# A change to a kernel

A Trainium2 kernel in Tile. Each change is traced through the code before it is run; then its result is given, and at the end why.

## The inputs

From the reference program:

~~~python
D_MODEL = 1024
BATCH = 1
SEQ = 1024
DEPTH = 1
ATT_HEADS = 8
HEAD_DIM = 64
ATT_WIDTH = ATT_HEADS * HEAD_DIM
CONV_GROUPS = 8
CONV_WIDTH = D_MODEL - ATT_WIDTH
CONV_K = 3
FFN_CONV_K = 3
D_FF = 2816
Q_BLOCK = 128
RMS_EPS = 1e-6
IN_COLS = 3 * ATT_WIDTH + 3 * CONV_WIDTH + 2 * D_MODEL
IN_SPLITS = (ATT_WIDTH, 2 * ATT_WIDTH, 3 * ATT_WIDTH,
             3 * ATT_WIDTH + CONV_WIDTH, 3 * ATT_WIDTH + 2 * CONV_WIDTH,
             3 * ATT_WIDTH + 3 * CONV_WIDTH, 3 * ATT_WIDTH + 3 * CONV_WIDTH + D_MODEL)
kernel_name = "hybrid_stickbreak_shortconv_convffn"
_drawn_inputs = setup_inputs
def setup_inputs(seed: int = 0) -> dict:
    key = jax.random.key(seed)
    ks = jax.random.split(key, 14)
    f32 = jnp.float32
    def nrm(k, shape, fan_in):
        return jax.random.normal(k, shape, f32) * (fan_in ** -0.5)
    def gain(k):
        return 1.0 + 0.05 * jax.random.normal(k, (DEPTH, D_MODEL), f32)
    return {
        "x": jax.random.normal(ks[0], (BATCH, SEQ, D_MODEL), f32),
        "norm_mix_pre": gain(ks[1]),
        "w_in": nrm(ks[2], (DEPTH, D_MODEL, IN_COLS), D_MODEL),
        "conv_mix_w": nrm(ks[3], (DEPTH, CONV_K, CONV_WIDTH), CONV_K),
        "w_att_branch": nrm(ks[4], (DEPTH, ATT_WIDTH, D_MODEL), ATT_WIDTH),
        "w_conv_branch": nrm(ks[5], (DEPTH, CONV_WIDTH, D_MODEL), CONV_WIDTH),
        "w_out": nrm(ks[6], (DEPTH, D_MODEL, D_MODEL), D_MODEL),
        "norm_mix_post": gain(ks[7]),
        "norm_ffn_pre": gain(ks[8]),
        "w_up": nrm(ks[9], (DEPTH, D_MODEL, 2 * D_FF), D_MODEL),
        "conv_ffn_w": nrm(ks[10], (DEPTH, FFN_CONV_K, 2 * D_FF), FFN_CONV_K),
        "w_down": nrm(ks[11], (DEPTH, D_FF, D_MODEL), D_FF),
        "norm_ffn_post": gain(ks[12]),
    }
def setup_inputs(seed=0):
    import zlib
    import numpy as np
    out = dict(_drawn_inputs(seed))
    spreads = {}
    factors = {}
    for name, (base, spread) in spreads.items():
        noise = np.random.default_rng([zlib.crc32(name.encode()), seed]).standard_normal(out[name].shape)
        drawn = base * np.exp(spread * noise) if base else spread * noise
        out[name] = __import__('jax').numpy.asarray(drawn.astype(out[name].dtype))
    for name, factor in factors.items():
        out[name] = (out[name] * factor).astype(out[name].dtype)
    return out
~~~

## The kernel

This version passes the check below. Parts that the changes do not touch are left out, as marked.

~~~python
from contextlib import ExitStack
import concourse.bass as bass
import concourse.tile as tile
from concourse import mybir
from concourse.bass import ds
from concourse.masks import make_identity
F16 = mybir.dt.float16
BF16 = mybir.dt.bfloat16
F32 = mybir.dt.float32
I32 = mybir.dt.int32
AF = mybir.ActivationFunctionType
ALU = mybir.AluOpType
AX = mybir.AxisListType
P = 128
T = 1024
D = 1024
KD = D // P
NH = 512
FF = 2816
NFF = FF // P
EPS = 1e-6
GROUPS = (2, 4, 4, 4, 4, 4)
KH = KD // 2
ENGINES = {mybir.EngineType.PE, mybir.EngineType.Activation, mybir.EngineType.DVE, mybir.EngineType.SP}
PASSES = ((0, 0), (0, 1), (1, 0))
class Layer:
    def __init__(self, tc, a):
        self.tc, self.nc, self.a = tc, tc.nc, a
    def slot(self, shape, dt, name):
        return self.slab.tile(shape, dt, tag="s", name=name)
    def small(self, name, w=8, keep=False):
        if keep:
            return self.const.tile([P, w], F32, tag=f"k_{name}", name=name, bufs=1)
        return self.smp.tile([P, w], F32, tag="sm", name=name)
    def junk(self, name):
        return self.junkp.tile([P, D], BF16, tag="junk", name=name)
    def sumsq(self, src, acc, name, w=D):
        self.nc.scalar.activation(self.junk(f"jk_{name}")[:, :w], src, AF.Square, accum_out=acc)
    def scale_of(self, sm, n, keep=False, slack=0):
        return self.scale_pow(*self.scale_mm(*self.scale_sum(sm, n, keep)), slack)
    def scale_sum(self, sm, n, keep=False):
# ... lines 42 to 56 left out
        ps = pool.tile(shape, F32, tag=tag, name=f"pr{self.nsc}")
        self.nc.tensor.matmul(ps[:, 0:1], self.ones, rb, start=True, stop=True)
        return r, ps
    def scale_pow(self, r, ps, slack=0):
# ... lines 61 to 68 left out
    def split(self, dst, src, s, name):
        self.nc.scalar.activation(dst[:, 0, :], src, AF.Copy, scale=s)
        self.nc.vector.scalar_tensor_tensor(dst[:, 1, :], src, s, dst[:, 0, :], ALU.mult, ALU.subtract)
    def mul(self, out, x, y):
        self.nc.vector.tensor_tensor(out, x, y, ALU.mult)
    def wfetch(self, name, srcs, pools=None, after=None):
        nc = self.nc
        ws, wst = (pools or (self.ws, "ws", self.wh, "wh"))[:2]
        sm = self.small(f"sm_{name}", w=8)
        st = []
        for i, src in enumerate(srcs):
# ... lines 80 to 86 left out
    def wsplit(self, name, sm, st, pools=None):
        nc = self.nc
        wh, wht = (pools or (self.ws, "ws", self.wh, "wh"))[2:]
        s, inv = self.scale_of(sm, len(st), keep=len(st) > 1)
        out = []
        for i, t in enumerate(st):
            w = wh.tile([P, 2, D], F16, tag=wht, name=f"wh_{name}_{i}")
            if name[:2] in self.pool_split:
                nc.gpsimd.tensor_scalar(t, t, s, 0.0, ALU.mult, ALU.add)
                nc.scalar.activation(w[:, 0, :], t, AF.Copy)
                nc.gpsimd.tensor_tensor(w[:, 1, :], t, w[:, 0, :], ALU.subtract)
            else:
                self.split(w, t, s, f"{name}_{i}")
            out.append(w)
        return out, inv
# ... lines 102 to 128 left out
    def plan_two(self, steps, names, at, when=None):
        nc = self.nc
        src = [dict(self.wseq)[n][0] for n in names]
# ... lines 132 to 135 left out
            h[i] = self.ws.tile([P, D], F32, tag="ws", name=f"ws_{names[i]}")
# ... lines 137 to 153 left out
        def high(i):
            w = self.wh.tile([P, 2, D], F16, tag="wh", name=f"wh_{names[i]}")
            nc.scalar.activation(w[:, 0, :], h[i], AF.Copy, scale=h["r"][:, 2 + i:3 + i])
            self.wdone[names[i]] = [w], h["r"][:, 4 + i:5 + i]
        def low(i):
            w = self.wdone[names[i]][0][0]
            nc.vector.scalar_tensor_tensor(w[:, 1, :], h[i], h["r"][:, 2 + i:3 + i], w[:, 0, :],
                                           ALU.mult, ALU.subtract)
# ... lines 162 to 165 left out
    def rstd_of(self, src, name):
        nc = self.nc
        sm = self.small(f"r_{name}", w=8)
        self.sumsq(src, sm[:, 0:1], f"n_{name}")
        return self.rstd(sm)
    def rstd(self, sm):
        nc = self.nc
        nc.vector.tensor_scalar(sm[:, 1:2], sm[:, 0:1], 1.0 / D, EPS, ALU.mult, ALU.add)
        nc.gpsimd.tensor_tensor(sm[:, 2:3], sm[:, 1:2], self.neghalf, ALU.pow)
        return sm[:, 2:3]
    def gain_scale(self, g, name, slack=0):
        nc = self.nc
        sm = self.small(f"g_{name}", keep=True)
# ... lines 179 to 185 left out
    def to_hT(self, hT, xn, s, tt, pool, tag, name):
        nc = self.nc
        pt = pool.tile([P, KD, P], F32, tag=tag, name=f"pt_{name}")
        for k in range(KD):
            nc.tensor.transpose(pt[:, k, :], xn[:, ds(k * P, P)], self.ident)
        hi = hT[:, 0, :, ds(tt * P, P)]
        nc.scalar.activation(hi, pt, AF.Copy, scale=s)
# ... lines 193 to 203 left out
    def build(self):
        tc, nc, a = self.tc, self.nc, self.a
        win, wv, wup = a["w_in_nt"], a["w_v"], a["w_up_nt"]
        seq = [("v", [wv[i] for i in range(4)])]
# ... lines 208 to 225 left out
        with ExitStack() as top:
# ... lines 227 to 230 left out
            self.ws = top.enter_context(tc.tile_pool(name="wsp", bufs=4))
            self.wh = top.enter_context(tc.tile_pool(name="whp", bufs=8))
            self.hp = top.enter_context(tc.tile_pool(name="hp", bufs=1))
            self.o16p = top.enter_context(tc.tile_pool(name="o16p", bufs=4))
# ... lines 235 to 237 left out
            self.ident = c.tile([P, P], F32, tag="ident", name="ident")
# ... lines 239 to 245 left out
            self.neghalf = c.tile([P, 1], F32, tag="neghalf", name="neghalf")
# ... lines 247 to 260 left out
    def mixer(self, mid):
        tc, nc, a = self.tc, self.nc, self.a
        hT = self.hp.tile([P, 2, KD, T], F16, tag="hT", name="hT")
        with ExitStack() as ph1:
# ... lines 265 to 271 left out
            pat = pha.enter_context(tc.tile_pool(name="pat", bufs=1, space=bass.MemoryType.PSUM))
            gb = self.slot([P, D], F32, "g_pre")
            xt, xr_, hs, wv = {}, {}, {}, []
# ... lines 275 to 320 left out
            def norm_turn(tt):
                pt = pat.tile([P, 2, NH], F32, tag="z", name=f"pt_pre{tt}", bufs=2)
                pt = pt.rearrange("p two (k t) -> p (two k) t", t=P)
# ... lines 324 to 329 left out
            def keep_busy(n):
                pw = pat.tile([P, NH], F32, tag="o", name="pw", bufs=1)
# ... lines 332 to 339 left out
            for i in range(4):
                rv.append(self.o16p.tile([P, D], F32, tag="o16", name=f"ws_v_{i}"))
# ... lines 342 to 344 left out
            wv += [self.wh.tile([P, 2, D], F16, tag="wh", name=f"wh_v_{i}") for i in range(4)]
# ... lines 346 to 395 left out
            def v_products(tt, q, ks):
                hi, wi = q
# ... lines 398 to 415 left out
            low = norm_turn(1)
# ... lines 417 to 427 left out
            low = norm_turn(2)
# ... lines 429 to 450 left out
            sgn = self.small("sgn", w=32, keep=True)
            smy = self.small("smy", w=16, keep=True)
            ys = {}
# ... lines 454 to 456 left out
            def qk_tile(j, which):
                w, inv = self.wdone[f"{which}{j}"]
# ... lines 459 to 462 left out
                for c in range(2):
# ... lines 464 to 467 left out
                    sl = ds(c * NH, NH)
# ... lines 469 to 478 left out
            def conv_tile(j):
# ... lines 480 to 482 left out
                for n, which in enumerate(("cc", "cx", "cb")):
                    w, inv = self.wdone[f"{which}{j}"]
# ... lines 485 to 493 left out
                    for c in range(2):
                        ps = pm.tile([P, NH], F32, tag="pm", name=f"p{which}{j}_{c}")
                        yield from self.cm_half(w[0], hT, ps, c)
                        sl = ds(c * NH, NH)
# ... lines 498 to 524 left out
                    def f():
                        t = self.slot([P, 2, T], F16, f"p16_{j}")
                        self.split(t, pf[j], h["s"], f"p{j}")
                        acts[0].append(t)
# ... lines 529 to 531 left out
            sig = {}
            def gate0(which, bi):
                w, inv = self.wdone[f"{which}0"]
# ... lines 535 to 541 left out
            def branch(bi, d, pm):
                which = ("wc", "wa")[bi]
                name = f"{which}{d // 2}"
                w, inv = self.wdone[name]
# ... lines 546 to 570 left out
            def scores(u, tt, tl):
                j, i, lo, nm = u["j"], tt, u["lo"], f"{u['nm']}{tl}"
                s = stk[j]
                W = min(NH, (i + 1) * P - lo)
# ... lines 575 to 585 left out
            def scan(t):
# ... lines 587 to 591 left out
                for h in range(2):
                    rev = R[:, h, 0:W][:, ::-1]
                    first = self.edge[:, NH - W:][:, ::-1] if u["top"] else self.zero.broadcast_to([P, W])
# ... lines 595 to 599 left out
            def weigh(t):
                W = t["W"]
# ... lines 602 to 615 left out
            def products(u):
                j, p, lo, NB = u["j"], u["p"], u["lo"], u["nb"]
                c = p // 2
                first = p % 2 == 0 and u["top"]
# ... lines 620 to 636 left out
                if p % 2 == 1 and u["end"]:
# ... lines 638 to 640 left out
                    sl = ds(c * NH, NH)
# ... lines 642 to 654 left out
            first = -56
# ... lines 656 to 677 left out
            lo_, hi_ = ds(0, NH), ds(NH, NH)
# ... lines 679 to 682 left out
            def add(out, x, y):
                nc.vector.tensor_tensor(out, x, y, ALU.add)
            def high(dst, src):
                nc.scalar.activation(dst[:, 0], src, AF.Copy)
            def low(dst, src):
                sub(dst[:, 1], src, dst[:, 0])
# ... lines 689 to 761 left out
        self.xp = self.top.enter_context(tc.tile_pool(name="xp", bufs=4))
        self.h7p = self.top.enter_context(tc.tile_pool(name="h7p", bufs=1))
        self.pz = pm = self.top.enter_context(tc.tile_pool(name="pz", bufs=8, space=bass.MemoryType.PSUM))
        self.sum_psum = (pm, [P, NH], "pm")
        m16 = []
        with ExitStack() as ph2:
            hB = self.h7p.tile([P, 2, 3, KH, NH], F16, tag="hB", name="hB")
            def plan_pair(steps, n, at):
# ... lines 770 to 787 left out
                def part(i, e):
                    ua, ug, s12 = self.praw[n][1:]
                    src = (ua, ug, s12, ua[:, hi_])[i]
                    w = h["w"][i] if i < 3 else h["w"][3][:, :, :NH]
                    if e == 0:
                        nc.scalar.activation(w[:, 0], src, AF.Copy, scale=h["s"])
                    else:
                        nc.vector.scalar_tensor_tensor(w[:, 1], src, h["s"], w[:, 0], ALU.mult, ALU.subtract)
                        if i == 0:
                            sub(ua[:, hi_], ua[:, hi_], s12[:, hi_])
                plan = [(fetch, 0), (lambda: squares(0), 10), (lambda: squares(1), 12), (done, 12), (total, 17),
                        (lambda: self.pair_sums(n), 22), (across, 30), (power, 31)]
                plan += [(lambda i=i, e=e: part(i, e), 32 + 4 * i + 3 * e) for i in range(4) for e in range(2)]
                for f, g in plan:
                    steps.setdefault(at + g, []).append(f)
            def branches(*ds_):
                for d in ds_:
                    for _ in branch(1, d, pm):
                        pass
            def merge_m(d):
                for which, yw in (("gc", "wc"), ("ga", "wa")):
                    y = ys[yw, d]
                    nc.vector.tensor_tensor(y, y, sig[which, d], ALU.mult)
                m = ys["wa", d]
                nc.vector.tensor_tensor(m, m, ys["wc", d], ALU.add)
                return m
            def split_m(d, m):
                t = self.o16p.tile([P, 2, T], F16, tag="o16", name=f"m16_{d}") if d < 4 else \
                    self.slot([P, 2, T], F16, f"m16_{d}")
                self.split(t, m, s_m, f"m{d}")
                m16.append(t)
            self.inv_h = inv_h
            ms = []
            def gated(which, yw):
                y = ys[yw, 0]
                nc.vector.tensor_tensor(y, y, sig[which, 0], ALU.mult)
            def merged():
                add(ys["wa", 0], ys["wa", 0], ys["wc", 0])
                ms.append(ys["wa", 0])
            later = [(branch(0, d, pm), 8) for d in range(4, 8)] + [(branch(1, d, pm), 8) for d in range(6)]
            place(block_halves(0), [n_fill + g for g in (4, 5, 7, 9)])
            place(block_sums(1), [n_fill + g for g in (8, 10, 12, 14, 17)])
            place(block_halves(1), [n_fill + g for g in (14, 16, 19, 21)])
            place(late_blocks(0), [n_fill + g for g in (52, 54, 56, 58, 58, 60, 62, 64, 66)])
            plan_pair(steps, "g1", n_fill + 22)
            steps.setdefault(n_fill + 3, []).append(lambda: gated("gc", "wc"))
            steps.setdefault(n_fill + 45, []).append(lambda: gated("ga", "wa"))
            steps.setdefault(n_fill + 47, []).append(merged)
            with tc.manual_schedule(engines=ENGINES):
                for g, n in later:
                    for _ in range(n):
                        for f in steps.pop(state["done"], ()):
                            f()
                        next(g)
                        state["done"] += 1
                    next(g, None)
            assert not steps, sorted(steps)
            self.pair_fetch("g2")
# ... lines 846 to 852 stand in the diff
                p = gp[d]
                p.prod(1)
                if d > 1:
                    gp[d - 1].prod(4)
                if 1 < d < 7:
                    self.pair_split(f"g{d + 1}")
                    self.pair_fetch(f"g{d + 2}" if d < 6 else "u0")
                if d > 1:
                    ms.append(merge_m(d - 1))
                    if d >= 4:
                        split_m(d - 1, ms[d - 1])
                p.prod(6)
                p.prod(5)
                p.prod(2)
                if d == 1:
                    self.pair_split("g2")
                    self.pair_fetch("g3")
                p.prod(7)
                p.prod(3)
                sig["gc", d], sig["ga", d] = p.ca, p.cg
                self.pair_sums(f"g{d + 2}" if d < 6 else "u0") if d < 7 else None
                if d < 3:
                    branches(5 + d)
                if d == 2:
                    nc.vector.tensor_scalar(smy, smy, 2.0, None, ALU.mult)
                    s_m, inv_m = self.scale_of(smy, 16, keep=True)
                    split_m(0, ms[0])
                    split_m(1, ms[1])
                if d == 3:
                    split_m(2, ms[2])
# ... lines 883 to 987 stand in the diff
            g = max(g for g in range(len(GROUPS)) if self.ff0[g] <= f)
            if self.ff0[g] == f:
                self.dsums[g] = self.small(f"sm_dn{g}", keep=True)
            t = self.slot([P, D], F32, f"ds{f}")
            nc.sync.dma_start(t, self.a["w_down"][f])
            self.sumsq(t, self.dsums[g][:, f - self.ff0[g]:f - self.ff0[g] + 1], f"dn{f}")
        self.dpos += n
    dpos, dsums = 0, {}
    def bank(self, name):
# ... lines 997 to 1012 stand in the diff
        s, inv = self.scale_of(sm, 2, slack=1)
        w = [self.wh.tile([P, 2, D], F16, tag="wh", name=f"wh_{n}_{i}") for i in range(4)]
        self.split(w[0], ua, s, f"{n}_0")
        hi = ds(NH, NH)
        nc.vector.tensor_tensor(ua[:, hi], ua[:, hi], s12[:, hi], ALU.subtract)
        self.split(w[1], ug, s, f"{n}_1")
        self.split(w[2], s12, s, f"{n}_2")
        self.split(w[3][:, :, :NH], ua[:, hi], s, f"{n}_3")
        self.pw[n] = w, inv
    def ffn(self):
        tc, nc, a = self.tc, self.nc, self.a
        ff0 = self.ff0
        f16, invd, yacc, draw = {}, {}, [None] * 8, self.dsums
        ng = len(GROUPS)
        def f_split(g):
            smf, ft = smfs[g], fts[g]
            s, inv = self.scale_of(smf, GROUPS[g], keep=True)
            f16[g] = []
            for n, fo in enumerate(ft):
                t = self.slot([P, 2, T], F16, f"f16_{g}_{n}")
                self.split(t, fo, s, f"f{g}_{n}")
                f16[g].append(t)
            invd[g] = inv
        def dn_split(g, wh=False):
            s, inv = self.scale_of(draw[g], GROUPS[g], keep=True)
            out = []
            for i in range(GROUPS[g]):
                t = self.ws.tile([P, D], F32, tag="ws", name=f"wd2_{g}_{i}")
                nc.sync.dma_start(t, a["w_down"][ff0[g] + i])
                w = self.wh.tile([P, 2, D], F16, tag="wh", name=f"wdh_{g}_{i}") if wh else \
                    self.slot([P, 2, D], F16, f"wdh_{g}_{i}")
                self.split(w, t, s, f"dn{g}_{i}")
                out.append(w)
            draw[g] = out, inv
        def down(g, within=None):
            w, inv = draw.pop(g)
            sm = self.small(f"sd{g}", keep=True)
            self.mul(sm[:, 0:1], invd[g], inv)
            for tt in range(8):
                yacc[tt] = (self.o16p.tile([P, D], F32, tag="o16", name=f"y{g}_{tt}") if tt < 4 else
                            self.xp.tile([P, D], F32, tag="x", name=f"y{g}_{tt}"))
# ... lines 1054 to 1060 left out
                def products(rounds, part):
                    for qs in rounds:
                        for k in range(GROUPS[g]):
                            for hi, wi in qs:
                                for n, (c0, cw) in part:
                                    nc.tensor.matmul(banks[n][:, :cw], f16[g][k][:, hi, ds(tt * P, P)],
                                                     w[k][:, wi, ds(c0, cw)], start=(hi, wi) == (0, 0) and k == 0,
                                                     stop=(hi, wi) == rounds[-1][-1] and k == GROUPS[g] - 1)
                for n in range(len(cols)):
                    banks.append(self.bank(f"pd{g}_{tt}_{n}"))
# ... lines 1071 to 1073 left out
                for n, (c0, cw) in enumerate(cols):
                    ps, sl = banks[n][:, :cw], ds(c0, cw)
# ... lines 1076 to 1085 left out
        def last_down():
            g = ng - 1
            w, inv = draw.pop(g)
# ... lines 1089 to 1092 left out
            x2, o, ss, r = {}, {}, {}, {}
            halves = [(0, NH), (NH, NH)]
# ... lines 1095 to 1097 left out
            def products(tt, qs, banks, begin, end):
                for k in range(GROUPS[g]):
                    for hi, wi in qs:
                        for ps, (c0, cw) in banks:
                            nc.tensor.matmul(ps[:, :cw], f16[g][k][:, hi, ds(tt * P, P)], w[k][:, wi, ds(c0, cw)],
                                             start=begin and (hi, wi) == qs[0] and k == 0,
                                             stop=end and (hi, wi) == qs[-1] and k == GROUPS[g] - 1)
            def summed(tt, n, ps, col):
                sl = ds(*col)
                y = yacc[tt][:, sl]
                nc.vector.scalar_tensor_tensor(y, ps[:, :col[1]], sm[:, 0:1], y, ALU.mult, ALU.add)
                nc.scalar.activation(self.junk(f"jf{tt}_{n}")[:, sl], y, AF.Square, scale=2.0 ** -5,
                                     accum_out=ss[tt][:, n:n + 1])
            def gained(tt, col):
                sl = ds(*col)
                nc.vector.tensor_tensor(o[tt][:, sl], yacc[tt][:, sl], gq[:, sl], ALU.mult)
            def root(tt, n):
                t = ss[tt]
                nc.vector.tensor_scalar(t[:, 4:5], t[:, 0:1], t[:, 1:2], EPS, ALU.add, ALU.add)
                if n > 2:
                    return
                nc.gpsimd.tensor_tensor(t[:, 5:6], t[:, 4:5], self.neghalf, ALU.pow)
                r[tt] = t[:, 5:6]
            def stored(tt, e):
                sl = ds(e * NH, NH)
                nc.vector.scalar_tensor_tensor(o[tt][:, sl], o[tt][:, sl], r[tt], x2[tt][:, sl], ALU.mult, ALU.add)
                nc.sync.dma_start(a["out"][ds(tt * P, P), sl], o[tt][:, sl])
            with tc.manual_schedule(engines=ENGINES):
                load(0)
                for tt in range(8):
# ... lines 1128 to 1164 left out
                    nc.vector.tensor_tensor(t[:, 5:6], t[:, 4:5], t[:, 2:3], ALU.add)
                    nc.gpsimd.tensor_tensor(t[:, 6:7], t[:, 5:6], self.neghalf, ALU.pow)
# ... lines 1167 to 1170 left out
        smfs = [self.small(f"sm_f{g}", keep=True) for g in range(ng)]
        fts = [[] for _ in range(ng)]
        prs = self.pairs
        def finish(f):
            g = max(g for g in range(ng) if ff0[g] <= f)
            fts[g].append(prs[f].finish(smfs[g][:, f - ff0[g]:f - ff0[g] + 1]))
        for g in range(ng):
            for n in range(GROUPS[g]):
# ... lines 1179 to 1181 left out
                if f >= 1 and not begun:
                    if f >= 2:
                        p.prod(1)
                    prs[f - 1].prod(4)
                if f >= 1 and f + 1 < NFF:
                    self.pair_split(f"u{f + 1}")
                if 1 <= f and f + 2 < NFF:
                    self.pair_fetch(f"u{f + 2}")
                if f >= 1 and not begun:
                    finish(f - 1)
                p.prod(6)
                if f >= 2:
                    p.prod(5)
                if f >= 2:
                    p.prod(2)
                p.prod(7)
                if n == 1 and g >= 1:
                    f_split(g - 1)
                    if g < ng - 1:
                        dn_split(g - 1)
                p.prod(3)
                if f == 0:
                    self.pair_sums("u2")
                if n == 1 and 1 <= g < ng - 1:
                    prs[f + 1].prod(1)
                    p.prod(4)
                    finish(f)
                    down(g - 1)
                if f >= 1 and f + 2 < NFF:
                    self.pair_sums(f"u{f + 2}")
                if n == 2:
                    self.dn_sums(GROUPS[g])
        dn_split(ng - 2)
        prs[NFF - 1].prod(4)
        finish(NFF - 1)
        dn_split(ng - 1, True)
        down(ng - 2, lambda: f_split(ng - 1))
        last_down()
class Pair:
# ... lines 1221 to 1233 stand in the diff
        bank = {1: "a", 2: "a", 5: "c", 3: "c"}.get(i, "b")
        first = i in (1, 6, 5)
        if first:
            self.ps[bank] = l.bank(f"p{self.name}{bank}")
        ps = self.ps[bank]
# ... lines 1239 to 1249 stand in the diff
    def evict(self, i, ps):
        l, nc, f = self.l, self.nc, self.name
        lo, hi = ds(0, NH), ds(NH, NH)
        if i == 1:
            self.ca, self.cg = self.out(f"ca{f}"), self.out(f"cg{f}")
            nc.scalar.activation(self.cg[:, lo], ps, AF.Copy)
        elif i == 6:
            nc.vector.tensor_tensor(self.ca[:, hi], ps, self.cg[:, lo], ALU.add)
        elif i == 5:
            self.ug = l.slot([P, T], F32, f"ug{f}")
            nc.scalar.activation(self.ug[:, lo], ps, AF.Copy)
        elif i == 2:
            self.c11(self.ca[:, lo], ps)
        elif i == 7:
            nc.vector.tensor_tensor(self.cg[:, hi], ps, self.cg[:, lo], ALU.add)
            nc.vector.tensor_tensor(self.cg[:, hi], self.cg[:, hi], self.ug[:, lo], ALU.add)
        elif i == 3:
            nc.vector.tensor_tensor(self.ca[:, hi], ps, self.ca[:, hi], ALU.add)
        else:
            nc.vector.tensor_tensor(self.cg[:, lo], ps, self.cg[:, lo], ALU.add)
class Gates(Pair):
    def out(self, name):
        return self.l.xp.tile([P, T], F32, tag="x", name=name)
    def sigmoid(self, dst, src):
        if not hasattr(self, "sc"):
            self.sc = self.l.small(f"sc_{self.name}")[:, 0:1]
            self.l.mul(self.sc, self.l.inv_h, self.inv)
        self.nc.scalar.activation(dst, src, AF.Sigmoid, scale=self.sc)
    def c11(self, dst, ps):
        self.sigmoid(dst, ps)
    def after(self, i):
        lo, hi = ds(0, NH), ds(NH, NH)
        if i in (3, 7, 4):
            t = {3: self.ca[:, hi], 7: self.cg[:, hi], 4: self.cg[:, lo]}[i]
            self.sigmoid(t, t)
class Up(Pair):
    def __init__(self, layer, f):
        super().__init__(layer, f"u{f}")
        self.f = f
    def out(self, name):
        return self.l.slot([P, T], F32, name)
    def c11(self, dst, ps):
        self.nc.scalar.activation(dst, ps, AF.Copy)
    def after(self, i):
        if i == 3:
            self.ua = self.conv(self.l.slot([P, T], F32, f"ua{self.f}"), self.ca, self.f, "a")
    def conv(self, u, c, idx, name):
        l, nc = self.l, self.nc
        sm = l.small(f"cw_{name}{self.f}")
        nc.vector.tensor_scalar(sm[:, 0:3], l.cfw[:, idx, :], self.inv, l.inv_h2, ALU.mult, ALU.mult)
        nc.scalar.activation(u, c, AF.Copy, scale=sm[:, 2:3])
        for lag in (1, 2):
            nc.vector.scalar_tensor_tensor(u[:, lag:], c[:, :T - lag], sm[:, 2 - lag:3 - lag], u[:, lag:],
                                           ALU.mult, ALU.add)
        return u
    def finish(self, acc):
        l, nc = self.l, self.nc
        ug = self.conv(self.ug, self.cg, NFF + self.f, "g")
        nc.scalar.activation(ug, ug, AF.Gelu_apprx_tanh)
        nc.vector.tensor_tensor(self.ua, ug, self.ua, ALU.mult)
        l.sumsq(self.ua, acc, f"f{self.f}")
        return self.ua
# ... lines 1312 to 1326 left out
        "wa": ytiles(np.asarray(w_att_branch)[0]),
        "wc": ytiles(np.asarray(w_conv_branch)[0]),
# ... lines 1329 to 1347 left out
~~~

## The check

Each version is built for the chip and then run in the instruction-level simulator with its race detector on. The run must end, and the outputs must be finite and agree with the reference within bounds. A version can fail by a data race, a semaphore race, a deadlock, NaN or inf, wrong values, a read of memory that it has not written, or a refusal by the build. The simulator fills memory that was never written with NaN and refuses most reads of bytes that still belong to an earlier tile. Tile gives a tile its slot at its first write; tiles of one tag take their slots in the order in which the code first writes them, while other ready work may be reordered; a deadlock over slots is found when the kernel is built.

## Change 1, to the kernel above

~~~diff
--- before.py
+++ after.py
@@ -846,7 +846,11 @@
             for f in late_blocks(1):
                 f()
             self.pair_sums("g2")
-            self.hA, self.hB = hT, hB
+            def block(i, hl, k):
+                if i in (5, 6, 7):
+                    return hB[:, hl, i - 5, k, :]
+                return hT[:, hl, k if i in (1, 4) else KH + k, lo_ if i in (1, 2) else hi_]
+            self.block = block
             gp = {d: Gates(self, f"g{d}") for d in range(1, 8)}
             wo_pools = (self.slab, "s", self.slab, "s")
             for d in range(1, 8):
@@ -883,105 +887,272 @@
                     self.dn_sums(GROUPS[0])
                 if d == 5:
                     wo_raw = self.wfetch("wo", [a["w_out"][k] for k in range(8)], wo_pools, after=ms[4])
+            s_wo, inv_wo = self.scale_of(wo_raw[0], 8, keep=True)
+            wo = []
+            def wo_split(k):
+                w = self.slot([P, 2, D], F16, f"wh_wo_{k}")
+                self.split(w, wo_raw[1][k], s_wo, f"wo_{k}")
+                wo.append(w)
+            wo_split(0)
+            wo_split(1)
+            self.pair_scale("u0")
             gp[7].prod(4)
-            wo, inv_wo = self.wsplit("wo", *wo_raw, wo_pools)
-            ms.append(merge_m(7))
-            split_m(7, ms[7])
             self.mul(sgn[:, 24:25], inv_m, inv_wo)
-        self.hA = hA = self.hp.tile([P, 2, KD, T], F16, tag="hT", name="hA")
-        self.hB = hB = self.h7p.tile([P, 2, 3, KH, NH], F16, tag="hB", name="hB2")
+            nc.vector.tensor_scalar(sgn[:, 25:26], sgn[:, 24:25], 2.0 ** -5, None, ALU.mult)
+        hA = self.hp.tile([P, 2, 2, KH, T], F16, tag="hT", name="hA")
+        hB = self.h7p.tile([P, 3, 2, KH, NH], F16, tag="hB", name="hB2")
+        def block(i, hl, k):
+            if i in (5, 6, 7):
+                return hB[:, i - 5, hl, k, :]
+            return hA[:, int(i in (2, 3)), hl, k, lo_ if i in (1, 2) else hi_]
+        self.block = block
         dram = self.top.enter_context(tc.tile_pool(name="dram", bufs=1, space=bass.MemoryType.DRAM))
         self.x2 = [dram.tile([P, D], F32, tag=f"x2_{tt}", name=f"x2d_{tt}") for tt in range(8)]
         self.yd = [dram.tile([P, D], F32, tag=f"yd_{tt}", name=f"yd_{tt}") for tt in range(8)]
-        gp = self.xp.tile([P, D], F32, tag="x", name="g_post")
-        nc.gpsimd.dma_start(gp, a["g_mix_post"].broadcast_to([P, D]))
+        gp_ = self.xp.tile([P, D], F32, tag="x", name="g_post")
+        nc.gpsimd.dma_start(gp_, a["g_mix_post"].broadcast_to([P, D]))
         gf = self.xp.tile([P, D], F32, tag="x", name="g_ffn")
         nc.gpsimd.dma_start(gf, a["g_ffn_pre"].broadcast_to([P, D]))
         s_h2, self.inv_h2 = self.gain_scale(gf, "ffn", 2)
-        def out_proj(tt):
-            xt = xr.pop(tt)
-            sm = self.small(f"r_post{tt}")
-            h = self.slot([P, D], F32, f"hn{tt}")
-            jk = self.junk(f"jk_n_post{tt}")
-            for nh in range(2):
-                ps = self.bank(f"py{tt}_{nh}")
-                sl = ds(nh * NH, NH)
-                for k in range(8):
-                    for p, (hi, wi) in enumerate(PASSES):
-                        nc.tensor.matmul(ps, m16[k][:, hi, ds(tt * P, P)], wo[k][:, wi, sl],
-                                         start=k == 0 and p == 0, stop=k == 7 and p == 2)
-                nc.scalar.activation(jk[:, sl], ps, AF.Square, scale=sgn[:, 24:25], accum_out=sm[:, 3 + nh:4 + nh])
-                nc.vector.scalar_tensor_tensor(h[:, sl], ps, sgn[:, 24:25], gp[:, sl], ALU.mult, ALU.mult)
-            nc.vector.tensor_tensor(sm[:, 0:1], sm[:, 3:4], sm[:, 4:5], ALU.add)
-            r = self.rstd(sm)
-            y = self.xp.tile([P, D], F32, tag="x", name=f"x2_{tt}")
-            nc.vector.scalar_tensor_tensor(y, h, r, xt, ALU.mult, ALU.add)
-            nc.sync.dma_start(self.x2[tt], y)
-            r2 = self.rstd_of(y, f"ffn{tt}")
-            nc.vector.scalar_tensor_tensor(h, y, r2, gf, ALU.mult, ALU.mult)
-            return h
-        def blocks(tt, h):
-            pt = [self.bank(f"pt{tt}_{e}") for e in range(2)]
-            for k in range(KD):
-                nc.tensor.transpose(pt[k // KH][:, ds((k % KH) * P, P)], h[:, ds(k * P, P)], self.ident)
-            sl = ds((tt % 4) * P, P)
-            p3 = [p.rearrange("p (k t) -> p k t", k=KH) for p in pt]
-            s2 = ds(NH + (tt % 4) * P, P)
-            b11, b21, b22, t4 = hA[:, :, :KH, sl], hA[:, :, KH:, sl], hA[:, :, KH:, s2], hA[:, :, :KH, s2]
-            t1, t2, t3 = [hB[:, :, e, :, sl] for e in range(3)]
-            if tt < 4:
-                for p, b in zip(p3, (b11, b21)):
-                    nc.scalar.activation(b[:, 0], p, AF.Copy, scale=s_h2)
-                    nc.vector.scalar_tensor_tensor(b[:, 1], p, s_h2, b[:, 0], ALU.mult, ALU.subtract)
-                return
-            tb = [self.slot([P, 2, KH, P], F32, f"tb{tt}_{e}") for e in range(2)]
-            def halves(dst, src):
-                nc.scalar.activation(dst[:, 0], src, AF.Copy)
-                nc.vector.tensor_tensor(dst[:, 1], src, dst[:, 0], ALU.subtract)
-            nc.vector.scalar_tensor_tensor(tb[0][:, 0], p3[0], s_h2, b11[:, 0], ALU.mult, ALU.subtract)
-            nc.vector.tensor_tensor(tb[0][:, 0], tb[0][:, 0], b11[:, 1], ALU.subtract)
-            halves(t1, tb[0][:, 0])
-            nc.vector.scalar_tensor_tensor(tb[0][:, 1], p3[1], s_h2, tb[0][:, 0], ALU.mult, ALU.subtract)
-            halves(t2, tb[0][:, 1])
-            hb = self.slot([P, 2, KH, P], F32, f"hb{tt}")
-            for e in range(2):
-                nc.scalar.activation(hb[:, e], p3[e], AF.Copy, scale=s_h2)
-            nc.vector.tensor_tensor(tb[1][:, 0], hb[:, 1], hb[:, 0], ALU.subtract)
-            nc.vector.tensor_tensor(tb[1][:, 1], b21[:, 0], tb[0][:, 1], ALU.subtract)
-            nc.vector.tensor_tensor(tb[1][:, 1], tb[1][:, 1], b21[:, 1], ALU.add)
-            halves(b22, hb[:, 1])
-            halves(t3, tb[1][:, 0])
-            halves(t4, tb[1][:, 1])
-        xr = {}
+        nc.vector.tensor_scalar(gf, gf, s_h2, None, ALU.mult)
+        self.pairs = {f: Up(self, f) for f in range(NFF)}
+        p0, p1 = self.pairs[0], self.pairs[1]
+        seq = (0, 4, 1, 5, 2, 6, 3, 7)
+        xr, h, sq, ps, y = {}, {}, {}, {}, {}
+        todo = []
+        def drain(n):
+            for f in todo[:n]:
+                f()
+            del todo[:n]
         def load_xr(tt):
             xr[tt] = self.ws.tile([P, D], F32, tag="ws", name=f"xr{tt}")
             nc.sync.dma_start(xr[tt], a["x"][ds(tt * P, P), :])
+        def begin(tt):
+            sq[tt] = self.small(f"r_post{tt}")
+            ps[tt] = [self.bank(f"py{tt}_{nh}") for nh in range(2)]
+        def products(tt, nh, ks):
+            for k in ks:
+                for p, (hi, wi) in enumerate(PASSES):
+                    nc.tensor.matmul(ps[tt][nh], m16[k][:, hi, ds(tt * P, P)], wo[k][:, wi, ds(nh * NH, NH)],
+                                     start=k == 0 and p == 0, stop=k == 7 and p == 2)
+        def taken(tt, nh):
+            if nh == 0:
+                h[tt] = self.slot([P, D], F32, f"hn{tt}")
+            sl = ds(nh * NH, NH)
+            nc.scalar.activation(self.junk(f"jk_n_post{tt}_{nh}")[:, sl], ps[tt][nh], AF.Square, scale=sgn[:, 25:26],
+                                 accum_out=sq[tt][:, nh:nh + 1])
+            nc.vector.scalar_tensor_tensor(h[tt][:, sl], ps[tt][nh], sgn[:, 24:25], gp_[:, sl], ALU.mult, ALU.mult)
+        def root(tt, second):
+            t = sq[tt]
+            if second:
+                nc.vector.tensor_scalar(t[:, 5:6], t[:, 4:5], EPS, None, ALU.add)
+                nc.gpsimd.tensor_tensor(t[:, 6:7], t[:, 5:6], self.neghalf, ALU.pow)
+            else:
+                nc.vector.tensor_scalar(t[:, 2:3], t[:, 0:1], t[:, 1:2], EPS, ALU.add, ALU.add)
+                nc.gpsimd.tensor_tensor(t[:, 3:4], t[:, 2:3], self.neghalf, ALU.pow)
+        def resid(tt):
+            y[tt] = self.xp.tile([P, D], F32, tag="x", name=f"x2_{tt}")
+            nc.vector.scalar_tensor_tensor(y[tt], h[tt], sq[tt][:, 3:4], xr[tt], ALU.mult, ALU.add)
+            nc.sync.dma_start(self.x2[tt], y[tt])
+        def squared(tt):
+            nc.scalar.activation(self.junk(f"jk_n_ffn{tt}"), y[tt], AF.Square, scale=2.0 ** -5,
+                                 accum_out=sq[tt][:, 4:5])
+        def normed(tt):
+            nc.vector.scalar_tensor_tensor(h[tt], y[tt], sq[tt][:, 6:7], gf, ALU.mult, ALU.mult)
+        def sub_(out, x, y):
+            nc.vector.tensor_tensor(out, x, y, ALU.subtract)
         hs = {}
-        load_xr(0)
-        for tt in range(8):
-            if tt + 1 < 8:
-                load_xr(tt + 1)
-            hs[tt] = out_proj(tt)
-            if tt == 0:
-                self.pair_split("u0")
-                self.pair_fetch("u1")
-            if tt == 3:
-                self.pair_sums("u1")
-                self.pair_split("u1")
-            if tt == 4:
-                self.pair_fetch("u2")
-            for t in {2: (0,), 3: (1,), 4: (2,), 5: (3, 4), 6: (5,), 7: (6,)}.get(tt, ()):
-                blocks(t, hs[t])
-        self.pairs = {f: Up(self, f) for f in range(NFF)}
-        p0, p1 = self.pairs[0], self.pairs[1]
-        p0.prod(1)
-        p1.prod(1)
-        p0.prod(2)
-        with tc.high_priority():
-            blocks(7, hs[7])
-        p1.prod(2)
-        p0.prod(5)
-        p1.prod(5)
+        def light_high(tt):
+            hs[tt] = self.wh.tile([P, 2, D], F16, tag="wh", name=f"hs{tt}").rearrange("p a (l c) -> p a l c", l=2)
+            nc.scalar.activation(hs[tt][:, :, 0], h[tt].rearrange("p (a c) -> p a c", a=2), AF.Copy)
+        def light_low(tt):
+            sub_(hs[tt][:, :, 1], h[tt].rearrange("p (a c) -> p a c", a=2), hs[tt][:, :, 0])
+            nc.sync.dma_start_transpose(hA.rearrange("p a l k t -> p (a l k) t")[:, :, ds(tt * P, P)],
+                                        hs[tt].rearrange("p a l c -> p (a l c)"))
+        def heavy(tt):
+            A, B = h[tt], h[tt - 4]
+            st = {}
+            dst = [hB[:, e].rearrange("p l k t -> p (l k) t")[:, :, ds((tt - 4) * P, P)] for e in range(3)]
+            dst += [hA[:, e].rearrange("p l k t -> p (l k) t")[:, :, ds(tt * P, P)] for e in range(2)]
+            def half(n):
+                if n == 4:
+                    return st["c"].rearrange("p c -> p c").bitcast(F16)[:, ds(D, D)]
+                t = "a" if n < 2 else "b"
+                if t not in st:
+                    st[t] = self.wh.tile([P, 2, D], F16, tag="wh", name=f"hs{tt}{t}")
+                return st[t][:, n % 2]
+            def high(n, src):
+                nc.scalar.activation(half(n)[:, :NH], src, AF.Copy)
+            def low(n, src):
+                sub_(half(n)[:, NH:], src, half(n)[:, :NH])
+                nc.sync.dma_start_transpose(dst[n], half(n))
+            def first():
+                sub_(B[:, lo_], A[:, lo_], B[:, lo_])
+                high(0, B[:, lo_])
+            def second():
+                st["c"] = self.wh.tile([P, D], F32, tag="wh", name=f"hs{tt}c")
+                sub_(st["c"][:, lo_], A[:, hi_], B[:, lo_])
+                high(1, st["c"][:, lo_])
+                high(4, A[:, hi_])
+            def third():
+                sub_(A[:, lo_], A[:, hi_], A[:, lo_])
+                high(2, A[:, lo_])
+            def fourth():
+                sub_(B[:, hi_], B[:, hi_], st["c"][:, lo_])
+                high(3, B[:, hi_])
+            todo.extend([first, second, lambda: low(0, B[:, lo_]), third, lambda: low(1, st["c"][:, lo_]), fourth,
+                         lambda: low(4, A[:, hi_]), lambda: low(2, A[:, lo_]), lambda: low(3, B[:, hi_])])
+        pt = {}
+        def turned(tt):
+            pt[tt] = [self.bank(f"pt{tt}_{e}") for e in range(2)]
+            for k in range(KD):
+                nc.tensor.transpose(pt[tt][k // KH][:, ds((k % KH) * P, P)], h[tt][:, ds(k * P, P)], self.ident)
+        def k_t(p):
+            return p.rearrange("p (k t) -> p k t", k=KH)
+        with tc.manual_schedule(engines=ENGINES):
+            load_xr(0)
+            load_xr(4)
+            yc, ya = ys["wc", 7], ys["wa", 7]
+            self.mul(yc, yc, sig["gc", 7])
+            wo_split(2)
+            wo_split(3)
+            self.mul(ya, ya, sig["ga", 7])
+            wo_split(4)
+            add(ya, ya, yc)
+            m7 = self.slot([P, 2, T], F16, "m16_7")
+            m16.append(m7)
+            nc.scalar.activation(m7[:, 0], ya, AF.Copy, scale=s_m)
+            wo_split(5)
+            nc.vector.scalar_tensor_tensor(m7[:, 1], ya, s_m, m7[:, 0], ALU.mult, ALU.subtract)
+            wo_split(6)
+            wo_split(7)
+            self.pair_first("u0")
+            for i in (2, 1, 3):
+                self.pair_part("u0", i)
+            begin(0), begin(4)
+            for k in range(8):
+                for tt in (0, 4):
+                    for nh in range(2):
+                        products(tt, nh, [k])
+            load_xr(1)
+            begin(1)
+            products(1, 0, range(8))
+            for tt in (0, 4):
+                taken(tt, 0), taken(tt, 1)
+                root(tt, False)
+            resid(0), squared(0)
+            resid(4), squared(4)
+            root(0, True)
+            taken(1, 0)
+            normed(0)
+            root(4, True)
+            light_high(0)
+            normed(4)
+            light_low(0)
+            products(1, 1, range(8))
+            heavy(4)
+            drain(1)
+            for m in range(3, 8):
+                t, prev = seq[m], seq[m - 1]
+                begin(t)
+                if m == 6:
+                    self.pair_scale("u1")
+                products(t, 0, range(8))
+                if m < 7:
+                    products(t, 1, range(8))
+                    load_xr(t)
+                if m == 5:
+                    self.pair_fetch("u1")
+                taken(prev, 1)
+                root(prev, False)
+                drain(1)
+                resid(prev), squared(prev)
+                if m == 7:
+                    load_xr(7)
+                drain(2)
+                root(prev, True)
+                if m == 6:
+                    self.pair_first("u1")
+                drain(1)
+                taken(t, 0)
+                normed(prev)
+                if prev == 3:
+                    drain(2)
+                elif prev < 4:
+                    light_high(prev)
+                    drain(2)
+                    light_low(prev)
+                    drain(1)
+                else:
+                    if m == 6:
+                        self.pair_sums("u1", self.ws.tile([P, D], F32, tag="ws", name="s12_u1"))
+                    heavy(prev)
+                    drain(3)
+            products(7, 1, range(5))
+            turned(3)
+            products(7, 1, range(5, 8))
+            s3, s7 = ds(3 * P, P), ds(NH + 3 * P, P)
+            def b_high(e):
+                nc.scalar.activation(hA[:, e, 0, :, s3], k_t(pt[3][e]), AF.Copy)
+            def b_low(e):
+                sub_(hA[:, e, 1, :, s3], k_t(pt[3][e]), hA[:, e, 0, :, s3])
+            b_high(0)
+            taken(7, 1)
+            b_low(0)
+            p0.mm(1)
+            root(7, False)
+            b_high(1)
+            hq = self.slot([P, 2, KH, P], F32, "hq")
+            nc.scalar.activation(hq[:, 0], k_t(pt[3][0]), AF.Copy)
+            b_low(1)
+            drain(2)
+            resid(7)
+            p0.take(1)
+            squared(7)
+            self.pair_part("u1", 2)
+            root(7, True)
+            p1.mm(1)
+            p1.take(1)
+            normed(7)
+            p0.mm(2)
+            p0.take(2)
+            turned(7)
+            p1.mm(2)
+            q0, q1 = pt[7]
+            tb = [self.slot([P, 2, KH, P], F32, f"tb{e}") for e in range(2)]
+            def halves(e, src, dst):
+                return (lambda: nc.scalar.activation(dst[:, 0], src, AF.Copy),
+                        lambda: sub_(dst[:, 1], src, dst[:, 0]))
+            t1, t2, t3, t4 = tb[0][:, 0], tb[0][:, 1], tb[1][:, 0], tb[1][:, 1]
+            h1, l1 = halves(0, t1, hB[:, 0, :, :, s3])
+            h2, l2 = halves(1, t2, hB[:, 1, :, :, s3])
+            h3, l3 = halves(2, t3, hB[:, 2, :, :, s3])
+            h4, l4 = halves(3, t4, hA[:, 0, :, :, s7])
+            h5, l5 = halves(4, hq[:, 1], hA[:, 1, :, :, s7])
+            sub_(t1, k_t(q0), hq[:, 0])
+            h1()
+            sub_(t2, k_t(q1), t1)
+            l1()
+            h2()
+            nc.scalar.activation(hq[:, 1], k_t(q1), AF.Copy)
+            p1.take(2)
+            p0.mm(5)
+            l2()
+            sub_(t3, hq[:, 1], k_t(q0))
+            h3()
+            h5()
+            sub_(t4, k_t(pt[3][1]), t2)
+            l3()
+            h4()
+            l5()
+            l4()
+            p0.take(5)
+            p1.mm(5)
+            p1.take(5)
+            drain(len(todo))
+        self.pair_part("u1", 1)
+        self.pair_part("u1", 3)
+        self.pair_fetch("u2")
     def dn_sums(self, n):
         nc = self.nc
         for f in range(self.dpos, min(NFF, self.dpos + n)):
@@ -997,16 +1168,36 @@
         return self.pz.tile([P, NH], F32, tag="pm", name=name)
     def pair_fetch(self, n):
         self.praw[n] = self.wfetch(n, self.psrc[n])
-    def pair_sums(self, n):
+    def pair_sums(self, n, s12=None):
         nc = self.nc
         sm, (ua, ug) = self.praw[n]
-        s12 = self.slot([P, D], F32, f"s12_{n}")
+        s12 = s12 or self.slot([P, D], F32, f"s12_{n}")
         lo, hi = ds(0, NH), ds(NH, NH)
         nc.vector.tensor_tensor(s12[:, lo], ug[:, lo], ug[:, hi], ALU.add)
         nc.vector.tensor_tensor(s12[:, hi], s12[:, lo], ua[:, lo], ALU.subtract)
         nc.vector.tensor_tensor(ug[:, lo], ua[:, lo], ug[:, lo], ALU.subtract)
         self.praw[n] = sm, ua, ug, s12
     praw, pw = {}, {}
+    def pair_scale(self, n):
+        s, inv = self.scale_of(self.praw[n][0], 2, slack=1)
+        self.pscale[n] = s
+        self.pw[n] = [None] * 4, inv
+    def pair_first(self, n):
+        w = self.pw[n][0]
+        w[0] = self.wh.tile([P, 2, D], F16, tag="wh", name=f"wh_{n}_0")
+        raw = self.praw[n][1]
+        self.split(w[0], raw[0] if isinstance(raw, list) else raw, self.pscale[n], f"{n}_0")
+    def pair_part(self, n, i):
+        w = self.pw[n][0]
+        w[i] = self.wh.tile([P, 2, D], F16, tag="wh", name=f"wh_{n}_{i}")
+        if i < 3:
+            self.split(w[i], self.praw[n][1 + i], self.pscale[n], f"{n}_{i}")
+            return
+        hi = ds(NH, NH)
+        sm, ua, ug, s12 = self.praw[n]
+        self.nc.vector.tensor_tensor(ua[:, hi], ua[:, hi], s12[:, hi], ALU.subtract)
+        self.split(w[3][:, :, :NH], ua[:, hi], self.pscale[n], f"{n}_3")
+    pscale = {}
     def pair_split(self, n):
         nc = self.nc
         sm, ua, ug, s12 = self.praw.pop(n)
@@ -1221,13 +1412,10 @@
     A = {1: (0, 0), 2: (0, 1), 3: (3, 0), 4: (1, 1), 5: (2, 0), 6: (2, 1), 7: (1, 0)}
     def __init__(self, layer, name):
         self.l, self.name, self.nc, self.ps = layer, name, layer.nc, {}
-    def block(self, i, hl, k):
-        hA, hB = self.l.hA, self.l.hB
-        lo, hi = ds(0, NH), ds(NH, NH)
-        if i in (5, 6, 7):
-            return hB[:, hl, i - 5, k, :]
-        return {1: hA[:, hl, k, lo], 2: hA[:, hl, KH + k, lo], 3: hA[:, hl, KH + k, hi], 4: hA[:, hl, k, hi]}[i]
     def prod(self, i):
+        self.mm(i)
+        self.take(i)
+    def mm(self, i):
         l, nc = self.l, self.nc
         w, self.inv = l.pw[self.name]
         wt, wc = self.A[i]
@@ -1239,11 +1427,13 @@
         n = 0
         for k in range(KH):
             for wi, hi in PASSES:
-                nc.tensor.matmul(ps, w[wt][:, wi, ds(wc * NH + k * P, P)], self.block(i, hi, k),
+                nc.tensor.matmul(ps, w[wt][:, wi, ds(wc * NH + k * P, P)], l.block(i, hi, k),
                                  start=first and n == 0, stop=n == 3 * KH - 1, skip_group_check=True)
                 n += 1
-        with l.tc.high_priority():
-            self.evict(i, ps)
+    def take(self, i):
+        bank = {1: "a", 2: "a", 5: "c", 3: "c"}.get(i, "b")
+        with self.l.tc.high_priority():
+            self.evict(i, self.ps[bank])
         self.after(i)
     def after(self, i):
         pass
~~~

### Trace

1. The diff, in order.
 - `self.hA, self.hB` gives way to a `block` closure over `hT` and `hB`.
 - The `wo` weights are split piecewise by `wo_split` (slab tag "s"); the scale of `u0` moves up, into a new call `pair_scale("u0")`; `sgn[:, 25:26]` is new.
 - `hA` becomes [P,2,2,KH,T] and `hB` [P,3,2,KH,NH], with a second `block`.
 - The out projection and the block building become one `manual_schedule` region using `ws`, `wh`, `x`, `pm`, "s", "sm" and `dma_start_transpose`.
 - `pair_sums` takes an optional `s12`; `pair_scale`, `pair_first` and `pair_part` are new.
 - `Pair.prod` is cut into `mm` and `take`.

2. First `block`. It closes over `hB`, a name rebound later to "hB2". Could a gate product read the new tile? The last caller is `gp[7].prod(4)`, which stands before `hB = self.h7p.tile(...)`. The cases agree with the removed method: 1 and 4 use `k`, 2 and 3 use `KH + k`; 1 and 2 take `lo_`. Closed.

3. Second `block` and who writes it. Block 1 is `hA[:,0]` low, 2 is `hA[:,1]` low, 3 is `hA[:,1]` high, 4 is `hA[:,0]` high, and 5 to 7 are `hB` 0 to 2. In `heavy`, `dst` is hB 0, 1, 2, then hA 0 and hA 1 at columns `tt*P`, at or above 512. The values are `first` A_lo−B_lo, `second` A_hi−t1, `third` A_hi−A_lo, `fourth` B_hi−t2, and half 4 is A_hi. The removed code had t1, t2, t3, t4 and b22 with the same signs. `third` overwrites A_lo only after `first` has read it, and `second` uses A_hi. Closed on values.

4. Transpose layout. `hs` is [P, a, l, 512], flattened to 2048 columns, so column block a·8+l·4+k meets `(a l k)` of `hA`. `half(n)` is 1024 columns, 8 blocks, meeting `(l k)`. The Trainium skill's DMA page asks for an HWDGE issuer, a 2-byte type, an SBUF destination, 32-byte alignment and a partition count that is a multiple of 16: SP, F16, SBUF, offsets of 256 bytes and 128 partitions fit. That page also warns that two transposing streams corrupt each other; every printed transpose here is on `nc.sync`, one stream. Closed.

5. `half(4)` shares tile c. `c` is [P,D] F32, 4096 bytes. `c[:, lo_]` is bytes 0 to 2047; the F16 view at `ds(D, D)` is bytes 2048 to 4095. They are disjoint, and 4096 bytes is also the size of a `[P,2,D]` F16 tile of tag "wh". The identity `rearrange` followed by `bitcast` is not shown used elsewhere, so its acceptance stays a small residue.

6. Do the `wh` slots (8) run out? `u0` holds four, leaving four.
 - `hs0`, then a4 at `heavy(4); drain(1)`.
 - m=3 (t=5, prev=1): `second` gives c4, then low 0, `third` gives b4, low 1 ends a4; `hs1` is written; `fourth` and low 4 end c4; low 2. At most four live.
 - m=4 (prev=5): low 3 ends b4; then a5, c5 and low 0.
 - m=5 (prev=2): b5, low 1, `fourth`, low 4, `hs2`, low 2, low 3.
 - m=6 (prev=6): `pair_first("u1")` takes one; a6, c6, low 0.
 - m=7 (prev=3): b6 makes u1_0, a6, c6, b6, exactly four. Low 1, `fourth`, low 4, low 2 and low 3 then empty `todo`.
 - The tail writes u1_2, then after the region u1_1 and u1_3: 4+4=8.
 Every slot's last reader stands before the write that needs it. Closed by the drain counts.

7. Does B get overwritten early? `heavy(4)` changes h[0] after `light_low(0)`; h[1] is finished at m=3 and `heavy(5)` comes at m=4; h[2] at m=5 and `heavy(6)` at m=6. Tiles 3 and 7 go through `turned` instead. Closed.

8. `ws` (4 slots). u0's `ua`, `ug`, xr0 and xr4 fill it; `load_xr(1)` follows `pair_part("u0", 3)`. At m=5: xr2, xr6 and two of u1. At m=6: xr6, xr3 and two of u1; `resid(6)` frees xr6 before `s12_u1` is written. At m=7 `load_xr(7)` stands after `resid(prev)`, which frees xr3. `pair_fetch("u2")` follows parts 1 and 3. Closed.

9. Tag "x" (4 slots). sig 7 takes two, `g_post` and `g_ffn` two, since g6's pair ends in `merge_m(6)` at d=7. The sig tiles end at the two `mul` calls; y0 and y4 then fit, and each later y follows the `normed` that ends an earlier one. Closed.

10. PSUM "pm" (8 banks). First four for tiles 0 and 4, plus py1_0: five. Each m holds about three, plus one for `pair_scale`. In the tail the live ones are pt3_1, pt7_0, pt7_1, u0's a and c, u1's a and c: at most seven after py7_1 and pt3_0 end. `turned(3)` between the two parts of `products(7, 1, ...)` writes other banks, so `first_mm` there leaves py7_1's bits alone, as the Trainium skill's PSUM page limits the clearing to the bank and quadrants written. Closed.

11. Slab. The bufs line is left out, so only a comparison is possible. Old: wo 8, m16 4, one hn, two tb and one hb, about 16. New at m=7: 8+4 and h6, h2, h3, h7, 16; the tail has no wo or m16. While wo is split, raw plus split is nine at most, as before. Nothing printed shows a higher peak.

12. Pair parts. `pair_first` for u0 reads whole `ua` before part 3 subtracts in place. For u1 it runs at m=6 while `praw` still holds a list, which `isinstance` handles; `pair_sums` then leaves `ua` intact and changes `ug[:, lo]` before part 1 splits `ug`. `p1.mm(5)` needs w[2], filled by `pair_part("u1", 2)`; mm 1 and 2 need w[0]. w[1] and w[3] come before `ffn`. Closed.

13. Tail order. `p0.mm(1)` follows `b_high(0)`, `b_low(0)`; `mm(2)` follows `b_low(1)`; `p0.mm(5)` follows `l1`. `hq[:, 1]` is written before `h5` and t3. Each vector subtract takes at most one PSUM input, within the PSUM page's limit of one tensor input. `take` of 1 stands before `mm(2)` adds to the same bank, as in `prod`. Closed.

14. Arithmetic. `sgn[:, 25:26]` carries 2^-5, so squares sum to the mean over 1024; EPS is added once in each root. `gf` is multiplied by `s_h2`, so `normed` gives the scaled h that the PSUM evictions formerly scaled. m16_7 is appended last, so `m16[k]` indices hold. `sgn` column 25 is read in `taken`.

15. Weighing. No fault survives. The riskiest new access is the DMA transposes into `hA` and `hB` with the bitcast half of c; step 4's block order and step 5's byte ranges close it. Residual doubt lies in the build's acceptance of the bitcast and in `high_priority` inside the manual region. The forecast is a pass.

Verdict before the run: it passes the check (chance of passing: 77 in 100).

### Result

The version passed the check.

## Why change 1 passed

A near version read memory that it had not written, or went out of bounds:

~~~text
RuntimeError: Attempt to read data for sbuf tensor hA_5289 (id: 576) accessed memory that's potentially conflicting with
  - hT_105 (line 263, 
~~~

From that version to this one:

~~~diff
--- before.py
+++ after.py
@@ -1092,5 +1092,4 @@
             turned(3)
             products(7, 1, range(5, 8))
-            p0.mm(1)
             s3, s7 = ds(3 * P, P), ds(NH + 3 * P, P)
             def b_high(e):
@@ -1101,4 +1100,5 @@
             taken(7, 1)
             b_low(0)
+            p0.mm(1)
             root(7, False)
             b_high(1)
~~~

The tightest place is the first up product. `p0.mm(1)` reads `hA[:, 0, hl, k, lo_]`, columns 0 to 511 for both halves. Tiles 0 to 2 arrive through `light_low`. Columns 384 to 511 come only from `b_high(0)` and `b_low(0)`, which write `hA[:, e, 0, :, s3]` and `hA[:, e, 1, :, s3]`. The code traces `p0.mm(1)` after both, so the dependency exists; `p0.mm(2)` likewise stands after `b_low(1)`.

The near version traced `p0.mm(1)` straight after `products(7, 1, range(5, 8))`, before either write. `hA` takes tag "hT" in `hp`, which has `bufs=1`, so it sits on the bytes of `hT`. The message names exactly `hA` and `hT`: a read of `hA` met bytes that still belonged to `hT`. It does not name the reading instruction. The reader is the moved matmul: the two versions differ in that one call alone, and no other printed instruction reads `hA` before `b_high(0)`.

The deciding rule comes from the check as stated and from the message: most reads of bytes that still belong to an earlier tile are refused, and this one was. Here Tile by itself makes a wait only for a write already traced. The other orderings, the `drain` counts and the byte split of `c`, hold by recount; no near run tests them.

The trace in hindsight. The forecast was right. Step 13 decided it: "`p0.mm(1)` follows `b_high(0)`, `b_low(0)`", the very order the near version broke. Step 15 ranked the transposes and the bitcast as riskiest, while the only demonstrated fault lay at step 13's line. Step 11 rested on the omitted slab size and a rough comparison. The pass settles that the build accepts the `rearrange` with `bitcast`, `high_priority` inside the manual region and the slab's space. It says nothing of the chip.

To carry over. When products are moved ahead in a manually ordered tail, list each column range the first product reads and check that the last tile's writes, high and low halves both, are traced before it, especially where the tile reuses a one-slot tag.
